# A change to a kernel

A Trainium2 kernel in Tile. Each change is traced through the code before it is run; then its result is given, and at the end why.

## The reference

~~~python
import jax, jax.numpy as jnp
from jax import lax
import numpy as np
D_MODEL = 1024
BATCH = 1
SEQ = 1024
DEPTH = 1
PLE_DIM = 256
POOL_GROUPS = 4
POOL_WIDTH = D_MODEL // 2
POOL_GROUP_DIM = POOL_WIDTH // POOL_GROUPS
POOL_WINDOWS = (2, 4, 8, 16)
MAX_WINDOW = 16
LRU_WIDTH = D_MODEL
LRU_HEADS = 8
LRU_HEAD_DIM = LRU_WIDTH // LRU_HEADS
CONV_WIDTH = 4
LRU_C = 8.0
N_BRANCHES = 2
D_FF = ((8 * D_MODEL // 3 + 255) // 256) * 256
RMS_EPS = 1e-6
IN_COLS = POOL_WIDTH + 2 * LRU_WIDTH + N_BRANCHES * D_MODEL
kernel_name = "hybrid_pool_rglru_gated_block"
def rms_norm(x, g):
    xf = x.astype(jnp.float32)
    return xf * lax.rsqrt(jnp.mean(xf * xf, axis=-1, keepdims=True) + RMS_EPS) * g.astype(jnp.float32)
def causal_multiscale_pool(z, w_grp, scale):
    B, S, _ = z.shape
    zf = z.astype(jnp.float32)
    csum = jnp.cumsum(zf, axis=1)
    csum_pad = jnp.pad(csum, ((0, 0), (MAX_WINDOW, 0), (0, 0)))
    pos = jnp.arange(S)
    outs = []
    for g, w in enumerate(POOL_WINDOWS):
        lo, hi = g * POOL_GROUP_DIM, (g + 1) * POOL_GROUP_DIM
        cur = csum[:, :, lo:hi]
        prev = csum_pad[:, MAX_WINDOW - w:MAX_WINDOW - w + S, lo:hi]
        count = jnp.minimum(pos + 1, w).astype(jnp.float32)[None, :, None]
        outs.append((cur - prev) / count - zf[:, :, lo:hi])
    pooled = jnp.stack(outs, axis=2)
    mixed = jnp.einsum('bsgc,gcd->bsgd', pooled, w_grp.astype(jnp.float32))
    return mixed.reshape(B, S, POOL_WIDTH) * scale.astype(jnp.float32)
def _linear_recurrence_combine(earlier, later):
    a1, b1 = earlier
    a2, b2 = later
    return a1 * a2, a2 * b1 + b2
def rglru_branch(z_x, z_g, conv_w, conv_b, w_rg, b_rg, w_ig, b_ig, lam):
    B, S, _ = z_x.shape
    f32 = jnp.float32
    xc = lax.conv_general_dilated(
        z_x.astype(f32), conv_w.astype(f32)[:, None, :], window_strides=(1,),
        padding=[(CONV_WIDTH - 1, 0)], dimension_numbers=('NWC', 'WIO', 'NWC'),
        feature_group_count=LRU_WIDTH) + conv_b.astype(f32)
    xh = xc.reshape(B, S, LRU_HEADS, LRU_HEAD_DIM)
    r = jax.nn.sigmoid(jnp.einsum('bshi,hij->bshj', xh, w_rg.astype(f32)) + b_rg.astype(f32)).reshape(B, S, LRU_WIDTH)
    ig = jax.nn.sigmoid(jnp.einsum('bshi,hij->bshj', xh, w_ig.astype(f32)) + b_ig.astype(f32)).reshape(B, S, LRU_WIDTH)
    log_a = -LRU_C * r * jax.nn.softplus(-lam.astype(f32))
    a = jnp.exp(log_a)
    mult = jnp.sqrt(jnp.maximum(1.0 - jnp.exp(2.0 * log_a), 0.0))
    mult = jnp.where((jnp.arange(S) == 0)[None, :, None], 1.0, mult)
    b = mult * ig * xc
    _, h = lax.associative_scan(_linear_recurrence_combine, (a, b), axis=1)
    return h * jax.nn.gelu(z_g.astype(f32))
def setup_inputs(seed: int = 0) -> dict:
    key = jax.random.key(seed)
    ks = jax.random.split(key, 32)
    f32 = jnp.float32
    nrm = lambda k, shape, fan_in: jax.random.normal(k, shape, f32) * (fan_in ** -0.5)
    gain = lambda k, shape: 1.0 + 0.02 * jax.random.normal(k, shape, f32)
    small = lambda k, shape: 0.02 * jax.random.normal(k, shape, f32)
    u = jax.random.uniform(ks[14], (DEPTH, LRU_WIDTH), f32, 0.9, 0.999)
    s = u ** (1.0 / LRU_C)
    lru_lambda = jnp.log(s) - jnp.log1p(-s)
    return {
        "x": jax.random.normal(ks[0], (BATCH, SEQ, D_MODEL), f32),
        "p": jax.random.normal(ks[1], (DEPTH, BATCH, SEQ, PLE_DIM), f32),
        "norm1_g": gain(ks[2], (DEPTH, D_MODEL)),
        "w_in": nrm(ks[3], (DEPTH, D_MODEL, IN_COLS), D_MODEL),
        "b_gate": small(ks[4], (DEPTH, N_BRANCHES, D_MODEL)),
        "pool_w": nrm(ks[5], (DEPTH, POOL_GROUPS, POOL_GROUP_DIM, POOL_GROUP_DIM), POOL_GROUP_DIM),
        "pool_scale": 1.0 + 0.1 * jax.random.normal(ks[6], (DEPTH, POOL_WIDTH), f32),
        "pool_proj": nrm(ks[7], (DEPTH, POOL_WIDTH, D_MODEL), POOL_WIDTH),
        "conv_w": nrm(ks[8], (DEPTH, CONV_WIDTH, LRU_WIDTH), CONV_WIDTH),
        "conv_b": small(ks[9], (DEPTH, LRU_WIDTH)),
        "w_rg": nrm(ks[10], (DEPTH, LRU_HEADS, LRU_HEAD_DIM, LRU_HEAD_DIM), LRU_HEAD_DIM),
        "b_rg": small(ks[11], (DEPTH, LRU_HEADS, LRU_HEAD_DIM)),
        "w_ig": nrm(ks[12], (DEPTH, LRU_HEADS, LRU_HEAD_DIM, LRU_HEAD_DIM), LRU_HEAD_DIM),
        "b_ig": small(ks[13], (DEPTH, LRU_HEADS, LRU_HEAD_DIM)),
        "lru_lambda": lru_lambda,
        "lru_proj": nrm(ks[15], (DEPTH, LRU_WIDTH, D_MODEL), LRU_WIDTH),
        "w_out": nrm(ks[16], (DEPTH, D_MODEL, D_MODEL), D_MODEL),
        "norm2_g": gain(ks[17], (DEPTH, D_MODEL)),
        "w_ffn_in": nrm(ks[18], (DEPTH, D_MODEL, 2 * D_FF), D_MODEL),
        "w_ffn_out": nrm(ks[19], (DEPTH, D_FF, D_MODEL), D_FF),
        "ple_norm_g": gain(ks[20], (DEPTH, D_MODEL)),
        "w_ple_gate": nrm(ks[21], (DEPTH, D_MODEL, D_MODEL), D_MODEL),
        "w_ple_proj": nrm(ks[22], (DEPTH, PLE_DIM, D_MODEL), PLE_DIM),
        "final_g": gain(ks[23], (D_MODEL,)),
    }
def reference(x, p, norm1_g, w_in, b_gate, pool_w, pool_scale, pool_proj, conv_w, conv_b,
              w_rg, b_rg, w_ig, b_ig, lru_lambda, lru_proj, w_out, norm2_g, w_ffn_in,
              w_ffn_out, ple_norm_g, w_ple_gate, w_ple_proj, final_g):
    B, S, _ = x.shape
    f32 = jnp.float32
    h = x.astype(f32)
    for i in range(DEPTH):
        u = rms_norm(h, norm1_g[i])
        z = u @ w_in[i].astype(f32)
        z_pool, z_lru, z_gelu, z_gate = jnp.split(
            z, [POOL_WIDTH, POOL_WIDTH + LRU_WIDTH, POOL_WIDTH + 2 * LRU_WIDTH], axis=-1)
        y_pool = causal_multiscale_pool(z_pool, pool_w[i], pool_scale[i]) @ pool_proj[i].astype(f32)
        y_lru = rglru_branch(z_lru, z_gelu, conv_w[i], conv_b[i], w_rg[i], b_rg[i],
                             w_ig[i], b_ig[i], lru_lambda[i]) @ lru_proj[i].astype(f32)
        gates = jax.nn.sigmoid(z_gate.reshape(B, S, N_BRANCHES, D_MODEL) + b_gate[i].astype(f32))
        merged = gates[:, :, 0, :] * y_pool + gates[:, :, 1, :] * y_lru
        h = h + merged @ w_out[i].astype(f32)
        v = rms_norm(h, norm2_g[i])
        g_ff, u_ff = jnp.split(v @ w_ffn_in[i].astype(f32), 2, axis=-1)
        h = h + (jax.nn.silu(g_ff) * u_ff) @ w_ffn_out[i].astype(f32)
        e = p[i].astype(f32) @ w_ple_proj[i].astype(f32)
        ple_gate = jax.nn.sigmoid(rms_norm(h, ple_norm_g[i]) @ w_ple_gate[i].astype(f32))
        h = h + ple_gate * e
    return rms_norm(h, final_g).astype(x.dtype)
_drawn_inputs = setup_inputs
def setup_inputs(seed=0):
    import zlib
    import numpy as np
    out = dict(_drawn_inputs(seed))
    spreads = {}
    factors = {'norm1_g': 5.045,
     'b_gate': 8.0,
     'b_rg': 8.0,
     'b_ig': 8.0,
     'norm2_g': 4.582,
     'ple_norm_g': 8.0,
     'final_g': 2.904}
    for name, (base, spread) in spreads.items():
        noise = np.random.default_rng([zlib.crc32(name.encode()), seed]).standard_normal(out[name].shape)
        drawn = base * np.exp(spread * noise) if base else spread * noise
        out[name] = __import__('jax').numpy.asarray(drawn.astype(out[name].dtype))
    for name, factor in factors.items():
        out[name] = (out[name] * factor).astype(out[name].dtype)
    return out
~~~

## The kernel

This version passes the check below.

~~~python
from collections import deque
from contextlib import ExitStack
import concourse.bass as bass
import concourse.tile as tile
from concourse import mybir
from concourse._compat import with_exitstack
F32 = mybir.dt.float32
BF16 = mybir.dt.bfloat16
F32R = mybir.dt.float32r
AF = mybir.ActivationFunctionType
ALU = mybir.AluOpType
ET = mybir.EngineType
P = 128
D = 1024
T = 1024
H = 512
KD = D // P
DFF = 2816
NJ = DFF // P
PLE = 256
KP = PLE // P
NG = 4
NH = 8
EPS = 1e-6
LRU_C = 8.0
NA = 51
NWARM = 10
NFIRST = 4
NHOLD = 4
CHUNKS = ((0, 3), (3, 7), (7, 11))
AHEAD = 3
LOADS = 2
RATE = 0.5
C_G1, C_BG, C_PS, C_CW, C_CB, C_BR, C_BI, C_LAM, C_G2, C_G3, C_GF = (
    0, 8, 24, 28, 60, 68, 76, 84, 92, 100, 108)
NCONST = 116
PRODUCT = {1: ("A11", "B11", "A"), 2: ("A12", "B21", "B"), 3: ("S4", "B22", "C"),
           4: ("A22", "T4", "A"), 5: ("S1", "T1", "C"), 6: ("S2", "T2", "A"), 7: ("S3", "T3", "A")}
class Unit:
    def __init__(self, wops, emit, post=None, pre=None, us=2.7):
        self.wops, self.emit, self.post, self.pre, self.us = wops, emit, post, pre, us
        self.ahead, self.loads = AHEAD, LOADS
        self.early = None
@with_exitstack
def hybrid_block(ctx: ExitStack, tc: tile.TileContext, xT, pT, vec, w_in, w_rgig, w_pool,
                 w_pproj, w_lru, w_out, w_fin, w_fout, w_pg, w_pp, outT):
    nc = tc.nc
    act, dve, pool, pe = nc.scalar, nc.vector, nc.gpsimd, nc.tensor
    cp = ctx.enter_context(tc.tile_pool(name="cp", bufs=1))
    ap_ = ctx.enter_context(tc.tile_pool(name="ap", bufs=1))
    dp = ctx.enter_context(tc.tile_pool(name="dp", bufs=1, space=bass.MemoryType.DRAM))
    pp = ctx.enter_context(tc.tile_pool(name="pp", bufs=8, space=bass.MemoryType.PSUM))
    ctx.enter_context(tc.manual_schedule(engines={ET.PE, ET.SP, ET.DVE, ET.Activation, ET.Pool}))
    def at(name, dt=F32):
        return ap_.tile([P, T], dt, name=name, tag="a", bufs=NA)
    def ps():
        return pp.tile([P, H], F32, name="ps", tag="ps")
    def spill(name):
        return dp.tile([P, T], F32, name=name, tag=name)
    LOW, HIGH = slice(0, H), slice(H, T)
    def store(out, x):
        pool.dma_start(out, x)
    warm = cp.tile([P, H], BF16, name="warm")
    dve.memset(warm, 1.0)
    wps = ps()
    for _ in range(NWARM):
        pe.matmul(wps, warm[:, :P], warm, start=True, stop=True)
    cv = cp.tile([P, NCONST], F32, name="cv")
    mean = cp.tile([P, 1], F32, name="mean")
    pool.memset(mean, 1.0 / D)
    ident = cp.tile([P, P], F32, name="ident")
    pool.memset(ident, 1.0)
    pool.affine_select(ident, ident, pattern=[[-1, P]], compare_op=ALU.is_equal, fill=0.0, base=0,
                       channel_multiplier=1)
    icnt = cp.tile([P, 16], F32, name="icnt")
    for t in range(16):
        pool.memset(icnt[:, t:t + 1], 1.0 / (t + 1))
    def col(base, i):
        return cv[:, base + i:base + i + 1]
    def hi(op, x):
        act.copy(op[:, :x.shape[1]], x)
    def lo(op, x):
        n = x.shape[1]
        dve.tensor_tensor(op[:, H:H + n], x, op[:, :n].bitcast(F32), ALU.subtract)
    def split(x, name):
        ops = at(name, F32R), at(name, F32R)
        for op, s in zip(ops, (LOW, HIGH)):
            hi(op, x[:, s])
        for op, s in zip(ops, (LOW, HIGH)):
            lo(op, x[:, s])
        return ops
    def split_scaled(x, scale, name):
        ops = at(name, F32R), at(name, F32R)
        for op, s in zip(ops, (LOW, HIGH)):
            act.activation(op[:, :H], x[:, s], AF.Copy, scale=scale)
        for op, s in zip(ops, (LOW, HIGH)):
            dve.scalar_tensor_tensor(op[:, H:], x[:, s], scale, op[:, :H].bitcast(F32), ALU.mult,
                                     ALU.subtract)
        return ops
    class Raw:
        def __init__(self, src):
            self.src, self.tile = src, None
        def load(self):
            if self.tile is None:
                n = self.src.shape[-1]
                self.tile = at("wr")
                nc.sync.dma_start(self.tile[:, :n], self.src)
    class Direct:
        def __init__(self, raw, a, b):
            self.raw, self.a, self.b = raw, a, b
        def load(self):
            self.raw.load()
        def first(self):
            self.x = self.raw.tile[:, self.a:self.b]
            self.op = at("w", F32R)
            hi(self.op, self.x)
        def second(self):
            lo(self.op, self.x)
            del self.x
    class PairOf:
        def __init__(self, src1, src2, shared, j):
            self.r1, self.r2 = Raw(src1), Raw(src2)
            self.shared, self.j = shared, j
            self.n = src1.shape[-1] // 2
        def place(self, name):
            n = self.n
            if name == "S2":
                t = self.shared[self.j // 2]
                return t[:, :n] if self.j % 2 == 0 else t[:, H:H + n]
            r, right = {"A11": (self.r1, 0), "S3": (self.r1, 0), "A12": (self.r1, 1), "S4": (self.r1, 1),
                        "A21": (self.r2, 0), "S1": (self.r2, 0), "A22": (self.r2, 1)}[name]
            return r.tile[:, right * n:(right + 1) * n]
        def operand(self, name):
            if name == "S2" and self.j // 2 not in self.shared:
                self.shared[self.j // 2] = at("s2")
            for f, out, a, b in {"S1": ((dve.tensor_sub, "S3", "A11", "A21"),
                                        (dve.tensor_add, "S1", "A21", "A22")),
                                 "S2": ((dve.tensor_sub, "S2", "A22", "S3"),),
                                 "S4": ((dve.tensor_sub, "S4", "A12", "S2"),)}.get(name, ()):
                f(self.place(out), self.place(a), self.place(b))
            return at("w", F32R), self.place(name)
    class Sum:
        def __init__(self, pair, name):
            self.pair, self.name = pair, name
        def load(self):
            if self.name in ("A11", "A12"):
                self.pair.r1.load()
            else:
                self.pair.r2.load()
        def first(self):
            self.op, self.x = self.pair.operand(self.name)
            hi(self.op, self.x)
        def second(self):
            lo(self.op, self.x)
            del self.x
    def mm3(bank, wop, c, xop, first, last, more=False):
        a, b = wop[:, c * P:(c + 1) * P], wop[:, H + c * P:H + (c + 1) * P]
        pe.matmul(bank, a, xop[:, :H], start=first, stop=False, skip_group_check=more)
        pe.matmul(bank, a, xop[:, H:], start=False, stop=False, skip_group_check=more)
        pe.matmul(bank, b, xop[:, :H], start=False, stop=last, skip_group_check=more)
    def mm6(banks, wop, c, xops, first, last):
        a, b = wop[:, c * P:(c + 1) * P], wop[:, H + c * P:H + (c + 1) * P]
        for w, s, f, e in ((a, LOW, first, False), (a, HIGH, False, False), (b, LOW, False, last)):
            for bank, xop in zip(banks, xops):
                pe.matmul(bank, w, xop[:, s], start=f, stop=e)
    background = deque()
    have = set()
    credit = [0.0]
    def step(g):
        try:
            return next(g)
        except StopIteration:
            background.remove(g)
            return 0.0
    def run_background(us):
        credit[0] = min(credit[0] + us, 3.0)
        waiting = []
        while credit[0] > 0:
            g = next((g for g in list(background)[:2] if g not in waiting), None)
            if g is None:
                return
            cost = step(g)
            if cost is None:
                waiting.append(g)
            else:
                credit[0] -= cost
                if g in background and len(background) > 1 and background[0] is g:
                    background[0], background[1] = background[1], background[0]
    def force(*keys):
        while any(k not in have for k in keys):
            assert background or inserted, keys
            for g in list(background)[:2]:
                step(g)
            while inserted:
                u = inserted.popleft()
                u.emit()
                u.post()
    def finish(g):
        for _ in g:
            pass
    units = []
    inserted = deque()
    def drive():
        wseq, place = [], {}
        for u in units:
            for w in u.wops:
                if id(w) not in place:
                    place[id(w)] = len(wseq)
                    wseq.append(w)
        loaded = made = done = 0
        at_w = -1
        before = None
        def after():
            if before is not None and before.post is not None:
                before.post()
        for u in units:
            while inserted:
                after()
                before = inserted.popleft()
                before.emit()
            after()
            before = u
            if u.early is not None:
                u.early()
            for w in u.wops:
                at_w = max(at_w, place[id(w)])
            last = min(at_w + u.ahead, len(wseq) - 1)
            while loaded < len(wseq) and loaded <= last + 1 + u.loads:
                wseq[loaded].load()
                loaded += 1
            while done < made and done <= last:
                wseq[done].second()
                done += 1
            while made < len(wseq) and made <= last + 1:
                if made - done >= 2:
                    wseq[done].second()
                    done += 1
                wseq[made].first()
                made += 1
            while done <= at_w:
                wseq[done].second()
                done += 1
            if u.pre is not None:
                u.pre()
            run_background(u.us * RATE)
            u.emit()
        after()
    def add_square(x, ss, first):
        if first:
            act.activation(ss, x, AF.Square)
        else:
            sq = at("sq")
            act.activation(sq, x, AF.Square)
            dve.tensor_add(ss, ss, sq)
    class Rstd:
        def __init__(self, ss, t0=0, t1=T):
            self.ss, self.t0, self.t1, self.n = ss, t0, t1, (t1 - t0) // P
        def sums(self, last=None):
            n = self.n
            m = ps()
            for i in range(n):
                t = self.t0 + i * P
                pe.matmul(m[:, i:i + 1], self.ss[:, t:t + P], mean, start=True, stop=last is None)
                if last is not None:
                    pe.matmul(m[:, i:i + 1], last[:, i * P:(i + 1) * P], mean, start=False, stop=True)
            sm = cp.tile([P, 3, 8], F32, name="sm", tag="sm", bufs=3)
            v, r, t = (sm[:, i, :n] for i in range(3))
            dve.tensor_scalar(v, m[:, :n], EPS, None, ALU.add)
            act.activation(t, v, AF.Sqrt)
            dve.reciprocal(r, t)
            dve.tensor_mul(t, r, r)
            dve.tensor_mul(t, t, v)
            dve.tensor_scalar(t, t, -0.5, 1.5, ALU.mult, ALU.add)
            dve.tensor_mul(r, r, t)
            self.v, self.r = v, r
        def spread(self, r=None, keep=True):
            r = self.r if r is None else r
            rep = at("rstd") if keep else None
            for b in range(0, self.n, 4):
                bank = ps()
                n = min(4, self.n - b)
                for i in range(n):
                    pe.matmul(bank[:, i * P:(i + 1) * P],
                              r[:, b + i:b + i + 1].broadcast_to([P, P]), ident, start=True, stop=True)
                if not keep:
                    return bank
                act.copy(rep[:, self.t0 + b * P:self.t0 + (b + n) * P], bank[:, :n * P])
            return rep
    class Acts:
        def __init__(self, nk=4):
            self.op, self.a, self.b, self.done, self.nk = {}, {}, {}, set(), nk
            self.steps = [(n, k, s) for n in ORDER for k, s in
                          [(0, 0)] + [p for k in range(1, nk) for p in ((k, 0), (k - 1, 1))] + [(nk - 1, 1)]]
        def source(self, name, k):
            t = (self.b if name in ("B21", "B22") else self.a)[k]
            return t[:, HIGH if name in ("B22", "T3") else LOW]
        def run(self, name, k, second):
            if (name, k, second) in self.done:
                return
            self.done.add((name, k, second))
            x = self.source(name, k)
            if second:
                lo(self.op[name, k], x)
                return
            a = self.a[k]
            if name == "T1":
                dve.tensor_sub(x, a[:, HIGH], x)
            elif name == "T2":
                b = self.b[k]
                dve.tensor_sub(x, b[:, HIGH], x)
                dve.tensor_sub(a[:, HIGH], b[:, HIGH], a[:, HIGH])
            elif name == "T4":
                dve.tensor_sub(x, self.b[k][:, LOW], x)
            self.op[name, k] = at("x" + name, F32R)
            hi(self.op[name, k], x)
        def make(self, name, part=1.0):
            mine = [s for s in self.steps if s[0] == name]
            for s in mine[:-int(-len(mine) * part // 1)]:
                self.run(*s)
    ORDER = ("B11", "T1", "T2", "B21", "T3", "B22", "T4")
    QS = (1, 5, 6, 2, 7, 3, 4)
    def strassen(acts, pairs, out_of, pre=None, nk=4, last=None, groups=None):
        ws = []
        banks = {}
        outs = {}
        n = len(pairs)
        groups = groups or [3] + [2] * ((n - 6) // 2) + [3]
        for size in groups:
            shared = {}
            ws += [PairOf(*p, shared, j) for j, p in enumerate(pairs[len(ws):len(ws) + size])]
        def unit(i, q, where, j, size):
            wname, xname, bname = PRODUCT[q]
            w = Sum(ws[i], wname)
            def emit():
                if (i, bname) not in banks:
                    banks[i, bname] = ps()
                bank = banks[i, bname]
                first = q in (1, 2, 5)
                for k in range(nk):
                    mm3(bank, w.op, k, acts.op[xname, k], first and k == 0, k == nk - 1,
                        not first)
            def post():
                if i not in outs:
                    outs[i] = out_of(i)
                outs[i](q, banks[i, bname])
            u = Unit([w], emit, post, us=0.68 * nk)
            if pre is not None and where == 0:
                u.pre = lambda: pre(q, j, size)
            elif last is not None and where == len(groups) - 1:
                u.pre = lambda: last(q, j, size)
            return u
        i = 0
        for where, size in enumerate(groups):
            units.extend(unit(i + j, q, where, j, size) for q in QS for j in range(size))
            i += size
    def some_operands(acts, k, names):
        for name in names:
            if name == "T2":
                acts.run("T1", k, 0)
                acts.run("T1", k, 1)
            acts.run(name, k, 0)
            yield {"T1": 0.7, "T2": 1.4, "T4": 0.7}.get(name, 0.1)
            yield None
            acts.run(name, k, 1)
            yield 0.7
    def prepare(acts):
        def pre(q, j, size):
            at_q = QS.index(q)
            if j == 0:
                acts.make(ORDER[at_q])
            if at_q + 1 < len(ORDER):
                acts.make(ORDER[at_q + 1], part=(j + 1) / size)
        return pre
    class Plain:
        def __init__(self, then1, then2):
            self.then = then1, then2
            self.z, self.left = None, {2, 3}
        def __call__(self, q, bank):
            if self.z is None:
                self.z = at("z"), at("z")
            self.left.discard(q)
            z1, z2 = self.z
            if q == 1:
                act.copy(z1[:, LOW], bank)
            elif q == 2:
                dve.tensor_add(z1[:, LOW], z1[:, LOW], bank)
            elif q == 6:
                act.copy(z1[:, HIGH], bank)
            elif q == 3:
                dve.tensor_add(z1[:, HIGH], z1[:, HIGH], bank)
            elif q == 5:
                act.copy(z2[:, HIGH], bank)
            elif q == 7:
                dve.tensor_add(z2[:, HIGH], z2[:, HIGH], bank)
            else:
                act.copy(z2[:, LOW], bank)
                self.then[1](z2)
            if q in (2, 3) and not self.left:
                self.then[0](z1)
    ps_raw = [at("pr") for _ in range(KP)]
    xk = [at("x") for _ in range(KD)]
    wpp_ops = [Direct(Raw(w_pp[m]), 0, PLE) for m in range(KD)]
    act.dma_start(cv, vec)
    for k in range(KD):
        nc.sync.dma_start(xk[k], xT[k])
    for k in range(KP):
        nc.sync.dma_start(ps_raw[k], pT[k])
        wpp_ops[k].load()
    for k in range(KP, KD):
        wpp_ops[k].load()
    ss1 = at("ss")
    for k in range(KD):
        add_square(xk[k], ss1, k == 0)
    pops = [(at("p", F32R), at("p", F32R)) for _ in ps_raw]
    for k in range(KP):
        for i in (0, 1):
            for f in (hi, lo):
                f(pops[k][i], ps_raw[k][:, (LOW, HIGH)[i]])
        wpp_ops[k].first()
        wpp_ops[k].second()
    for w in wpp_ops[KP:]:
        w.first()
        w.second()
    e_spill = [spill(f"e{m}") for m in range(KD)]
    norm1 = Rstd(ss1)
    state = {}
    def ple_unit(m):
        banks = []
        w = wpp_ops[m]
        def emit():
            if m == 0:
                norm1.sums()
            banks.extend((ps(), ps()))
            for k in range(KP):
                if k == 1 and m == 2:
                    state["rstd1"] = norm1.spread()
                for bank, xop in zip(banks, pops[k]):
                    mm3(bank, w.op, k, xop, k == 0, k == KP - 1)
        def post():
            e = at("e")
            act.copy(e[:, LOW], banks[0])
            act.copy(e[:, HIGH], banks[1])
            store(e_spill[m], e)
        u = Unit([], emit, post)
        if m < 2:
            u.ahead, u.loads = -2, 6
        else:
            u.ahead = min(2 * m - 4, AHEAD)
        return u
    beside = [ple_unit(m) for m in range(NFIRST, KD)]
    for m in range(NFIRST):
        units.append(ple_unit(m))
    xa = Acts()
    def normed(x, g):
        dve.scalar_tensor_tensor(x, x, g, state["rstd1"], ALU.mult, ALU.mult)
    prepare_x = prepare(xa)
    def pre_z(q, j, size):
        if q == 1 and j:
            for k in (2 * j - 2, 2 * j - 1):
                normed(xk[4 + k], col(C_G1, 4 + k))
                xa.b[k] = xk[4 + k]
        prepare_x(q, j, size)
        if q == 4:
            have.add("xa")
    sc = cp.tile([P, 8, NH], F32, name="sc")
    e_, d_, s_, s2, acc, mx, nsp, psp = (sc[:, i, :] for i in range(8))
    def softplus():
        while "xa" not in have:
            yield None
        lam = cv[:, C_LAM:C_LAM + NH]
        act.activation(e_, lam, AF.Abs)
        act.activation(e_, e_, AF.Exp, scale=-1.0)
        pool.tensor_scalar(d_, e_, 2.0, None, ALU.add)
        yield None
        dve.reciprocal(d_, d_)
        pool.tensor_mul(s_, e_, d_)
        pool.tensor_mul(s2, s_, s_)
        pool.tensor_scalar(acc, s2, 1.0 / 17, 1.0 / 15, ALU.mult, ALU.add)
        for q in (13, 11, 9, 7, 5, 3, 1):
            pool.tensor_mul(acc, acc, s2)
            pool.tensor_scalar(acc, acc, 1.0 / q, None, ALU.add)
        pool.tensor_mul(acc, acc, s_)
        pool.tensor_scalar(mx, lam, -1.0, 0.0, ALU.mult, ALU.max)
        pool.tensor_add(acc, acc, acc)
        pool.tensor_add(acc, acc, mx)
        pool.tensor_scalar(nsp, acc, -LRU_C, None, ALU.mult)
        pool.tensor_scalar(psp, acc, LRU_C, None, ALU.mult)
        yield 0.4
    def kept_operands(a, b, out, k, key):
        acts = Acts(1)
        acts.a[0], acts.b[0] = a, b
        for name in ORDER:
            acts.run(name, 0, 0)
            yield {"T1": 0.7, "T2": 1.4, "T4": 0.7}.get(name, 0.1)
            yield None
            acts.run(name, 0, 1)
            store(out[name, k], acts.op.pop((name, 0)).bitcast(F32))
            yield 0.7
        have.add((key, k))
    class Loaded:
        def __init__(self, src, key, k0, n, order, begin, step):
            self.src, self.key, self.k0, self.op = src, key, k0, {}
            self.order, self.begin, self.step, self.units = order, begin, step, 0
        def load_some(self, every=False):
            n = len(self.order) if every else int((self.units - self.begin) / self.step) + 1
            self.units += 1
            for name, k in self.order[len(self.op):max(n, 0)]:
                force((self.key, self.k0 + k))
                self.op[name, k] = at("l" + name, F32R)
                nc.sync.dma_start(self.op[name, k].bitcast(F32), self.src[name, self.k0 + k])
    gl_spill = [spill(f"gl{c}") for c in range(NH)]
    y_spill = [spill(f"y{c}") for c in range(NH)]
    g_spill = [spill(f"g{i}") for i in range(16)]
    m_spill = [spill(f"mx{i}") for i in range(NG)]
    def chain(c, z):
        while "xa" not in have:
            yield None
        if c % 2:
            for _ in range(5):
                yield None
        xc = at("xc")
        act.activation(xc, z, AF.Identity, scale=col(C_CW, 3 * NH + c), bias=col(C_CB, c))
        yield None
        for j in (2, 1, 0):
            d = 3 - j
            dve.scalar_tensor_tensor(xc[:, d:], z[:, :T - d], col(C_CW, j * NH + c), xc[:, d:],
                                     ALU.mult, ALU.add)
            if j == 2:
                wr = at("wrg")[:, :2 * P]
                nc.sync.dma_start(wr, w_rgig[c])
            yield 1.3
        w = at("wrgo", F32R)
        xo = {0: at("xc0", F32R)}
        hi(w, wr)
        hi(xo[0], xc[:, LOW])
        yield None
        lo(w, wr)
        lo(xo[0], xc[:, LOW])
        yield 1.1
        r, ig = at("r"), at("ig")
        def half(h):
            banks = []
            def emit():
                banks.extend((ps(), ps()))
                for i in (0, 1):
                    mm3(banks[i], w, i, xo[h], True, True)
            def post():
                s = (LOW, HIGH)[h]
                act.activation(r[:, s], banks[0], AF.Sigmoid, bias=col(C_BR, c))
                act.activation(ig[:, s], banks[1], AF.Sigmoid, bias=col(C_BI, c))
                have.add(("rg", c, h))
            return Unit([], emit, post)
        yield None
        inserted.append(half(0))
        xo[1] = at("xc1", F32R)
        hi(xo[1], xc[:, HIGH])
        yield None
        lo(xo[1], xc[:, HIGH])
        yield 0.7
        yield None
        inserted.append(half(1))
        while ("rg", c, 1) not in have:
            yield None
        th, q = at("th"), at("q")
        act.activation(th, r, AF.Tanh, scale=psp[:, c:c + 1])
        act.activation(r, r, AF.Exp, scale=nsp[:, c:c + 1])
        act.activation(q, r, AF.Square)
        dve.tensor_mul(ig, ig, xc)
        yield 1.2
        yield None
        dve.scalar_tensor_tensor(th, q, 1.0, th, ALU.add, ALU.mult)
        dve.tensor_scalar(th, th, 0.0, None, ALU.max)
        yield 1.9
        act.activation(th, th, AF.Sqrt)
        pool.memset(th[:, 0:1], 1.0)
        while ("gl", c) not in have:
            yield None
        gl = at("gl")
        nc.sync.dma_start(gl, gl_spill[c])
        yield None
        dve.tensor_mul(ig, ig, th)
        yield 1.2
        dve.tensor_tensor_scan(ig, r, ig, 0.0, ALU.mult, ALU.add)
        yield 2.3
        dve.tensor_mul(ig, ig, gl)
        yield 1.2
        store(y_spill[c], ig)
        have.add(("y", c))
    wpo = {}
    def pooling(gi, z):
        while "xa" not in have:
            yield None
        w = 2 << gi
        cur = z
        for i in range(gi + 1):
            d = 1 << i
            nxt = at("ws")
            pool.tensor_copy(nxt[:, :d], cur[:, :d])
            dve.tensor_add(nxt[:, d:], cur[:, d:], cur[:, :T - d])
            cur = nxt
            yield 1.3
        wr = at("wrp")[:, :P]
        nc.sync.dma_start(wr, w_pool[:, gi * P:(gi + 1) * P])
        dve.tensor_mul(cur[:, :w], cur[:, :w], icnt[:, :w])
        dve.tensor_sub(cur[:, :w], cur[:, :w], z[:, :w])
        dve.scalar_tensor_tensor(cur[:, w:], cur[:, w:], 1.0 / w, z[:, w:], ALU.mult, ALU.subtract)
        yield 1.6
        wo = at("wpo", F32R)
        xo = {0: at("pl0", F32R)}
        hi(wo, wr)
        hi(xo[0], cur[:, LOW])
        yield None
        lo(wo, wr)
        lo(xo[0], cur[:, LOW])
        yield 0.9
        mx_ = at("mx")
        def half(h):
            bank = []
            def emit():
                bank.append(ps())
                mm3(bank[0], wo, 0, xo[h], True, True)
            def post():
                act.activation(mx_[:, (LOW, HIGH)[h]], bank[0], AF.Copy, scale=col(C_PS, gi))
                if h == 1:
                    store(m_spill[gi], mx_)
                    have.add(("mx", gi))
            return Unit([], emit, post)
        yield None
        inserted.append(half(0))
        xo[1] = at("pl1", F32R)
        hi(xo[1], cur[:, HIGH])
        yield None
        lo(xo[1], cur[:, HIGH])
        yield 0.7
        yield None
        inserted.append(half(1))
        yield 0.1
    ZP, ZL, ZG, ZS = 0, 4, 12, 20
    def then(i):
        def lru(z):
            background.append(chain(i - ZL, z))
            if i == ZL + NH - 1:
                background.append(begin_mixed())
        def pool_(z):
            background.append(pooling(i, z))
        def gelu(z):
            act.activation(z, z, AF.Gelu_apprx_tanh)
            store(gl_spill[i - ZG], z)
            have.add(("gl", i - ZG))
        def gate(z):
            act.activation(z, z, AF.Sigmoid, bias=col(C_BG, i - ZS))
            store(g_spill[i - ZS], z)
        return gate if i >= ZS else gelu if i >= ZG else lru if i >= ZL else pool_
    zs = []
    rest = [(ZS + i, ZS + i + 1) for i in range(0, 16, 2)]
    rest[1:1] = [(ZP, ZP + 1)]
    rest[3:3] = [(ZP + 2, ZP + 3)]
    for c in range(0, NH, 2):
        zs += [(ZL + c, ZL + c + 1), (ZG + c, ZG + c + 1)] + rest[:2]
        rest = rest[2:]
    zs += rest
    background.append(softplus())
    def last_z(q, j, size):
        if q == 6:
            have.add("free")
    strassen(xa, [(w_in[a], w_in[b]) for a, b in zs],
             lambda i: Plain(then(zs[i][0]), then(zs[i][1])), pre_z, last=last_z)
    def early():
        for k in range(4):
            normed(xk[k], col(C_G1, k))
            xa.a[k] = xk[k]
            xa.run("B11", k, 0)
            if k:
                xa.run("B11", k - 1, 1)
        xa.run("B11", 3, 1)
    units[NFIRST].early = early
    for i, u in enumerate(beside):
        units.insert(NFIRST + 1 + 2 * i, u)
    def plain(srcs, nk, xs_of, done, pre=None, side=1, order=None, ahead=AHEAD):
        order = order or range(nk)
        mine = {}
        for m, src in enumerate(srcs):
            raws = Raw(src)
            banks = {}
            parts = [(a, min(a + 4, nk)) for a in range(0, nk, 4)]
            for a, b in parts:
                w = Direct(raws, a * P, b * P)
                def emit(m=m, w=w, a=a, b=b, banks=banks):
                    if a == 0:
                        banks[m] = ps(), ps()
                    xs = xs_of()
                    for k in order[a:b]:
                        mm6(banks[m], w.op, k % 4, xs[k], k == order[0], k == order[-1])
                def post(m=m, b=b, banks=banks):
                    if b == nk:
                        done(m, banks[m])
                def before(m=m, a=a):
                    if pre is not None:
                        pre(m, a)
                mine[m, a] = Unit([w], emit, post, before, us=1.36 * (b - a))
        seq = [(m, a) for a, b in parts for m in range(side)]
        seq += [(m, a) for m in range(side, len(srcs)) for a, b in parts]
        for u in mine.values():
            u.ahead = ahead
        units.extend(mine[i] for i in seq)
    mixed, ys = {}, {}
    t0 = {}
    gate_of = {}
    def load_gate(i):
        gate_of[i] = at("g")
        nc.sync.dma_start(gate_of[i], g_spill[i])
    def reload(src, into, key, name):
        x = at(name)
        nc.sync.dma_start(x, src)
        yield None
        yield None
        ops = into[key] = at(name, F32R), at(name, F32R)
        hi(ops[0], x[:, LOW])
        hi(ops[1], x[:, HIGH])
        yield None
        lo(ops[0], x[:, LOW])
        lo(ops[1], x[:, HIGH])
        have.add((name, "op", key))
        yield 1.4
    def begin_mixed():
        while "free" not in have or any(("mx", g) not in have for g in range(NG)):
            yield None
        for gi in range(NG):
            background.append(reload(m_spill[gi], mixed, gi, "mx"))
        load_gate(0)
    def pre_pproj(m, a):
        if m == 0:
            force(*[("y", c) for c in range(NH)], *[("mx", "op", g) for g in range(NG)])
            for c in range(NH):
                background.append(reload(y_spill[c], ys, c, "y"))
        if m + 1 < KD:
            load_gate(m + 1)
    def done_pproj(m, banks):
        g = gate_of.pop(m)
        for b, s in zip(banks, (LOW, HIGH)):
            dve.tensor_mul(g[:, s], g[:, s], b)
        t0[m] = g
    plain([w_pproj[m] for m in range(KD)], NG, lambda: mixed, done_pproj, pre_pproj)
    ms = {}
    def pre_lru(m, a):
        if m == 0 and a == 0:
            force(*[("y", "op", c) for c in range(4)])
            load_gate(8)
        if m == 0 and a == 4:
            force(*[("y", "op", c) for c in range(4, NH)])
        if a == 0 and m + 1 < KD:
            load_gate(8 + m + 1)
    def done_lru(m, banks):
        g = gate_of.pop(8 + m)
        for b, s in zip(banks, (LOW, HIGH)):
            dve.tensor_mul(g[:, s], g[:, s], b)
        dve.tensor_add(g, g, t0.pop(m))
        ms[m] = split(g, "m")
    plain([w_lru[m] for m in range(KD)], KD, lambda: ys, done_lru, pre_lru, 2)
    h_spill = [spill(f"h{m}") for m in range(KD)]
    va = Acts()
    xr = {}
    def load_xr(m):
        xr[m] = at("xr")
        nc.sync.dma_start(xr[m], xT[m])
    def pre_out(m, a):
        if a == 0:
            if m == 0:
                state["ss2"] = at("ss")
                state["rep1"] = norm1.spread()
                load_xr(0)
            if m + 1 < KD:
                load_xr(m + 1)
    def residual(m):
        def then(z):
            h = xr.pop(m)
            for b, s in zip(z, (LOW, HIGH)):
                dve.tensor_add(h[:, s], h[:, s], b)
            store(h_spill[m], h)
            v = at("v")
            dve.scalar_tensor_tensor(v, h, col(C_G2, m), state["rep1"], ALU.mult, ALU.mult)
            if m % 2 == 0:
                va.a[m // 2] = v
                background.append(some_operands(va, m // 2, ("B11", "T1")))
            else:
                va.b[m // 2] = v
                background.append(some_operands(va, m // 2, ("T2",)))
            add_square(h, state["ss2"], m == 0)
            if m == KD - 1:
                state["norm2"] = Rstd(state["ss2"])
        return then
    plain([w_out[m] for m in range(KD)], KD, lambda: ms, lambda m, banks: residual(m)(banks), pre_out, 2)
    f_spill = [spill(f"f{j}") for j in range(NJ)]
    prepare_v = prepare(va)
    def pre_fin(q, j, size):
        prepare_v(q, j, size)
        if q == 5 and j == 0:
            state["norm2"].sums()
            n2 = state["norm2"]
            ratio = cp.tile([P, 8], F32, name="ratio")
            dve.reciprocal(ratio, norm1.r)
            dve.tensor_mul(ratio, ratio, n2.r)
            state["ratio"] = ratio
        if q == 7 and j == 0:
            state["rep2"] = state["norm2"].spread(state["ratio"])
        if q == 4:
            have.add("va")
    class Gated:
        def __init__(self, j):
            self.j, self.g, self.u, self.left = j, None, None, 7
        def __call__(self, q, bank):
            if self.g is None:
                self.g, self.u = at("fg"), at("fu")
            g, u = self.g, self.u
            if q == 1:
                act.copy(g[:, LOW], bank)
            elif q == 2:
                dve.tensor_add(g[:, LOW], g[:, LOW], bank)
            elif q == 6:
                act.copy(g[:, HIGH], bank)
            elif q == 3:
                dve.tensor_add(g[:, HIGH], g[:, HIGH], bank)
            elif q == 5:
                act.copy(u[:, HIGH], bank)
            elif q == 7:
                dve.tensor_add(u[:, HIGH], u[:, HIGH], bank)
            else:
                dve.tensor_mul(u[:, LOW], bank, state["rep2"][:, LOW])
            self.left -= 1
            if not self.left:
                background.append(self.last())
        def last(self):
            while "va" not in have:
                yield None
            rep, g, u = state["rep2"], self.g, self.u
            dve.tensor_mul(g, g, rep)
            act.activation(g, g, AF.Silu)
            dve.tensor_mul(u[:, HIGH], u[:, HIGH], rep[:, HIGH])
            yield 1.9
            yield None
            dve.tensor_mul(u, u, g)
            f_tile[self.j] = u
            yield 1.2
            if self.j % 2:
                k = self.j // 2
                background.append(kept_operands(f_tile.pop(2 * k), f_tile.pop(2 * k + 1), f_spill, k, "f"))
    f_tile = {}
    f_spill = {(n, k): dp.tile([P, T], F32, name=f"f{n}_{k}", tag=f"f{n}_{k}")
               for n in ORDER for k in range(NJ // 2)}
    hs, v2 = {}, {}
    class Residual:
        def __init__(self, c, i):
            self.c, self.i, self.left = c, i, [4, 3]
            if c == 0:
                for m in (2 * i, 2 * i + 1):
                    hs[m] = at("h")
        def __call__(self, q, bank):
            h = hs[2 * self.i], hs[2 * self.i + 1]
            if self.c == 1 and q == 2:
                self.h = at("hr"), at("hr")
                for t in (0, 1):
                    nc.sync.dma_start(self.h[t], h_spill[2 * self.i + t])
            for t, s in {1: ((0, LOW),), 2: ((0, LOW),), 6: ((0, HIGH),), 3: ((0, HIGH),),
                         5: ((1, HIGH),), 7: ((1, HIGH),), 4: ((1, LOW),)}[q]:
                if self.c == 0 and q in (1, 5, 6, 4):
                    act.copy(h[t][:, s], bank)
                else:
                    dve.tensor_add(h[t][:, s], h[t][:, s], bank)
                self.left[t] -= 1
                if not self.left[t] and self.c == 1:
                    dve.tensor_add(h[t], h[t], self.h[t])
                if not self.left[t] and self.c == len(CHUNKS) - 1:
                    complete.append(2 * self.i + t)
                    if "room" in have:
                        some_v2()
    complete = deque()
    def some_v2():
        while complete:
            done_fout(complete.popleft())
    def done_fout(m):
        if "ss3" not in state:
            state["ss3"] = at("ss")
            first = True
        else:
            first = False
        v2[m] = split_scaled(hs[m], col(C_G3, m), "v2")
        add_square(hs[m], state["ss3"], first)
    chunks = [Loaded(f_spill, "f", k0, k1 - k0, [(n, k) for n in ORDER for k in range(k1 - k0)],
                     4 if k0 == 0 else 3, 1.1 if k0 == 0 else 0.8) for k0, k1 in CHUNKS]
    def next_chunk(c):
        def last(q, j, size):
            if c < len(CHUNKS):
                chunks[c].load_some()
                return
            if q == QS[3]:
                have.add("room")
            if "room" in have and complete:
                done_fout(complete.popleft())
        return last
    strassen(va, [(w_fin[j], w_fin[NJ + j]) for j in range(NJ)], Gated, pre_fin,
             last=next_chunk(0))
    for c, (k0, k1) in enumerate(CHUNKS):
        def pre_fout(q, j, size, c=c):
            chunks[c].load_some()
        strassen(chunks[c], [(w_fout[2 * i, :, k0 * 2 * P:k1 * 2 * P],
                              w_fout[2 * i + 1, :, k0 * 2 * P:k1 * 2 * P]) for i in range(KD // 2)],
                 lambda i, c=c: Residual(c, i), pre_fout, k1 - k0, next_chunk(c + 1), [2, 2])
    def run_all():
        while background:
            for g in list(background)[:2]:
                step(g)
    es = {}
    def load_e(m):
        es[m] = at("e")
        nc.sync.dma_start(es[m], e_spill[m])
    def ple_gate(m, s, bank, ss, last=False):
        hm = hs[m][:, s]
        g = state["gp"] = at("pg")
        g = g[:, :H]
        dve.tensor_mul(g, bank, state["rstd3"][:, s])
        act.activation(g, g, AF.Sigmoid)
        some()
        dve.tensor_mul(g, g, es[m][:, s])
        dve.tensor_add(hm, hm, g)
        if m == 0:
            act.activation(ss[:, s], hm, AF.Square)
        else:
            sq = at("sq")[:, :H]
            act.activation(sq, hm, AF.Square)
            some()
            if last:
                return sq
            dve.tensor_add(ss[:, s], ss[:, s], sq)
    def put_out(rstd4, m, s):
        hm = hs[m][:, s]
        dve.scalar_tensor_tensor(hm, hm, col(C_GF, m), rstd4, ALU.mult, ALU.mult)
        nc.sync.dma_start(outT[m, :, s], hm)
    todo = deque()
    def some():
        if todo:
            put_out(*todo.popleft())
    def pre_pg(m, a):
        if m == 0 and a == 0:
            run_all()
            state["ss4"] = at("ss4")
            load_e(0)
            load_e(1)
        elif a == 0 and m + 1 < KD:
            load_e(m + 1)
        if m == 0 and a == 4:
            state["norm3"] = Rstd(state["ss3"])
            state["norm3"].sums()
    def done_pg(m, banks):
        if "rstd3" not in state:
            state["rstd3"] = state["norm3"].spread()
        for b, s in zip(banks, (LOW, HIGH)):
            ple_gate(m, s, b, state["ss4"])
    plain([w_pg[m] for m in range(KD - NHOLD)], KD, lambda: v2, done_pg, pre_pg, 3,
          (0, 1, 2, 3, 4, 6, 5, 7), 8)
    tails = {}
    for m in range(KD - NHOLD, KD):
        r = Raw(w_pg[m])
        tails[m] = Direct(r, 0, H), Direct(r, H, T)
    halves = {}
    for p, s in enumerate((LOW, HIGH)):
        for m in range(KD - NHOLD, KD):
            bank = []
            def emit(p=p, m=m, bank=bank):
                bank.append(ps())
                for k in range(KD):
                    if p == 1 and m == KD - NHOLD + 1 and k == 1:
                        halves[0] = Rstd(state["ss4"], 0, H)
                        halves[0].sums()
                    mm3(bank[0], tails[m][k // 4].op, k % 4, v2[k][p], k == 0, k == KD - 1)
                if p == 1 and m == KD - NHOLD + 1:
                    rep = halves[0].spread(keep=False)
                    todo.extend((rep, i, LOW) for i in range(KD))
            def post(p=p, m=m, s=s, bank=bank):
                end = p == 1 and m == KD - 1
                sq = ple_gate(m, s, bank[0], state["ss4"], end)
                if not end:
                    some()
                    return
                while todo:
                    some()
                n4 = Rstd(state["ss4"], H, T)
                n4.sums(sq)
                rep = n4.spread(keep=False)
                for i in range(KD):
                    put_out(rep, i, HIGH)
            def pre(p=p, m=m):
                if p == 0 and m + 1 < KD:
                    load_e(m + 1)
            u = Unit(list(tails[m]), emit, post, pre, us=5.4)
            u.ahead = 8
            units.append(u)
    drive()
def kernel(**inputs):
    import numpy as np
    import concourse.bacc as bacc
    from concourse.bass_utils import run_bass_kernel_spmd
    a = {k: np.asarray(v) for k, v in inputs.items()}
    def cols(v):
        return v.reshape(-1, P).T
    def tiles(w):
        k, m = w.shape
        return np.ascontiguousarray(
            w.reshape(k // P, P, m // P, P).transpose(2, 1, 0, 3)).reshape(m // P, P, k)
    vec = np.concatenate([
        cols(a["norm1_g"][0]), cols(a["b_gate"][0].reshape(-1)), cols(a["pool_scale"][0]),
        cols(a["conv_w"][0].reshape(-1)), cols(a["conv_b"][0]), cols(a["b_rg"][0].reshape(-1)),
        cols(a["b_ig"][0].reshape(-1)), cols(a["lru_lambda"][0]), cols(a["norm2_g"][0]),
        cols(a["ple_norm_g"][0]), cols(a["final_g"])], axis=1)
    def pairs(w):
        return w.reshape(KD // 2, 2, P, -1).transpose(1, 0, 2, 3).reshape(D, -1)
    blocks = [2 * k + i for k0, k1 in CHUNKS for i in (0, 1) for k in range(k0, k1)]
    arrays = {
        "xT": a["x"][0].T.reshape(KD, P, T),
        "pT": a["p"][0, 0].T.reshape(KP, P, T),
        "vec": vec,
        "w_in": tiles(a["w_in"][0]),
        "w_rgig": np.concatenate([a["w_rg"][0], a["w_ig"][0]], axis=2),
        "w_pool": a["pool_w"][0].transpose(1, 0, 2).reshape(P, NG * P),
        "w_pproj": tiles(a["pool_proj"][0]),
        "w_lru": tiles(a["lru_proj"][0]),
        "w_out": tiles(a["w_out"][0]),
        "w_fin": tiles(pairs(a["w_ffn_in"][0])),
        "w_fout": tiles(a["w_ffn_out"][0].reshape(NJ, P, D)[blocks].reshape(DFF, D)),
        "w_pg": tiles(a["w_ple_gate"][0]),
        "w_pp": tiles(a["w_ple_proj"][0]),
    }
    arrays = {k: np.ascontiguousarray(v) for k, v in arrays.items()}
    nc = bacc.Bacc("TRN2", target_bir_lowering=False, num_devices=1)
    args = [nc.dram_tensor(k, v.shape, F32, kind="ExternalInput").ap() for k, v in arrays.items()]
    args.append(nc.dram_tensor("outT", (KD, P, T), F32, kind="ExternalOutput").ap())
    with tile.TileContext(nc) as tc:
        hybrid_block(tc, *args)
    r = run_bass_kernel_spmd(nc, [arrays], core_ids=[0])
    got = np.asarray(r.results[0]["outT"])
    return np.ascontiguousarray(got.reshape(D, T).T).reshape(1, T, D)
~~~

## The check

Each version is built for the chip and then run in the instruction-level simulator with its race detector on. The run must end, and the outputs must be finite and agree with the reference within bounds. A version can fail by a data race, a semaphore race, a deadlock, NaN or inf, wrong values, a read of memory that it has not written, or a refusal by the build. The simulator fills memory that was never written with NaN and refuses most reads of bytes that still belong to an earlier tile. Tile gives a tile its slot at its first write; tiles of one tag take their slots in the order in which the code first writes them, while other ready work may be reordered; a deadlock over slots is found when the kernel is built.

## Change 1, to the kernel above

~~~diff
--- before.py
+++ after.py
@@ -24,7 +24,7 @@
 EPS = 1e-6
 LRU_C = 8.0
 NA = 51
-NWARM = 10
+NWARM = 52
 NFIRST = 4
 NHOLD = 4
 CHUNKS = ((0, 3), (3, 7), (7, 11))
@@ -62,9 +62,11 @@
         pool.dma_start(out, x)
     warm = cp.tile([P, H], BF16, name="warm")
     dve.memset(warm, 1.0)
-    wps = ps()
-    for _ in range(NWARM):
-        pe.matmul(wps, warm[:, :P], warm, start=True, stop=True)
+    def keep_warm(n):
+        wps = ps()
+        for _ in range(n):
+            pe.matmul(wps, warm[:, :P], warm, start=True, stop=True)
+    keep_warm(NWARM)
     cv = cp.tile([P, NCONST], F32, name="cv")
     mean = cp.tile([P, 1], F32, name="mean")
     pool.memset(mean, 1.0 / D)
@@ -255,17 +257,25 @@
     class Rstd:
         def __init__(self, ss, t0=0, t1=T):
             self.ss, self.t0, self.t1, self.n = ss, t0, t1, (t1 - t0) // P
+        def first_sums(self):
+            m = ps()
+            for i in range(self.n):
+                t = self.t0 + i * P
+                pe.matmul(m[:, i:i + 1], self.ss[:, t:t + P], mean, start=True, stop=True)
+            self.sm = cp.tile([P, 3, 8], F32, name="sm", tag="sm", bufs=3)
+            dve.tensor_scalar(self.sm[:, 0, :self.n], m[:, :self.n], EPS, None, ALU.add)
         def sums(self, last=None):
             n = self.n
-            m = ps()
-            for i in range(n):
-                t = self.t0 + i * P
-                pe.matmul(m[:, i:i + 1], self.ss[:, t:t + P], mean, start=True, stop=last is None)
-                if last is not None:
-                    pe.matmul(m[:, i:i + 1], last[:, i * P:(i + 1) * P], mean, start=False, stop=True)
-            sm = cp.tile([P, 3, 8], F32, name="sm", tag="sm", bufs=3)
-            v, r, t = (sm[:, i, :n] for i in range(3))
-            dve.tensor_scalar(v, m[:, :n], EPS, None, ALU.add)
+            if last is None:
+                self.first_sums()
+            else:
+                m = ps()
+                for i in range(n):
+                    pe.matmul(m[:, i:i + 1], last[:, i * P:(i + 1) * P], mean, start=True, stop=True)
+                keep_warm(5)
+            v, r, t = (self.sm[:, i, :n] for i in range(3))
+            if last is not None:
+                dve.tensor_add(v, v, m[:, :n])
             act.activation(t, v, AF.Sqrt)
             dve.reciprocal(r, t)
             dve.tensor_mul(t, r, r)
@@ -975,6 +985,10 @@
                 if p == 1 and m == KD - NHOLD + 1:
                     rep = halves[0].spread(keep=False)
                     todo.extend((rep, i, LOW) for i in range(KD))
+                if p == 1 and m == KD - 1:
+                    halves[1] = Rstd(state["ss4"], H, T)
+                    halves[1].first_sums()
+                    keep_warm(9)
             def post(p=p, m=m, s=s, bank=bank):
                 end = p == 1 and m == KD - 1
                 sq = ple_gate(m, s, bank[0], state["ss4"], end)
@@ -983,9 +997,8 @@
                     return
                 while todo:
                     some()
-                n4 = Rstd(state["ss4"], H, T)
-                n4.sums(sq)
-                rep = n4.spread(keep=False)
+                halves[1].sums(sq)
+                rep = halves[1].spread(keep=False)
                 for i in range(KD):
                     put_out(rep, i, HIGH)
             def pre(p=p, m=m):
~~~

### Trace

1. The diff, hunk by hunk.
   - `NWARM` goes from 10 to 52: a trip count of PE matmuls.
   - The warm-up becomes `keep_warm(n)`. Each call takes one `ps()` tile (tag "ps", 8 slots, one 2 KiB bank each) and writes it n times from `warm`.
   - `Rstd.first_sums` is new: one "ps" tile `m`, one "sm" tile (3 slots) kept as `self.sm`, and `v = m + EPS`.
   - `sums(last)` with `last` given makes a "ps" tile from `last` alone, calls `keep_warm(5)`, and adds `m` into `v`.
   - The emit of unit p=1, m=7 creates `halves[1]` over columns 512 to 1023, then runs `first_sums()` and `keep_warm(9)`.
   - The final post uses `halves[1]` where it built `n4`.

2. `keep_warm(52)` at the start. The operands are `warm[:, :P]` (128x128 bf16) and `warm` (128x512 bf16), and the output is 512 fp32 columns, exactly one bank. `dve.memset(warm, 1.0)` comes first, and Tile orders the reads behind it. Every trip has `start=True, stop=True`, so trips 1, 26 and 52 each overwrite and leave no group open. No engine reads the tile, so its release depends only on PE. `warm` has its own name and tag in `cp` with one slot, so nothing takes its bytes before the late calls. The function is defined after `ps` and `warm`, and every call comes later. Only time is added.

3. `sums()` with `last` None, used by norm1, norm2, norm3 and `halves[0]`. `first_sums` writes columns i = 0..7 (or 0..3) of `m`, each with `start=True, stop=True`. Does a later `start` destroy an earlier column of the same bank? The Trainium skill's PSUM page states that a first-matmul flag clears the written bits of the bank and not its data. No closed column is added to again, so column 0 survives until `dve.tensor_scalar` reads `m[:, :n]`. Then `v, r, t` are three rows of `self.sm`: `v` is written in `first_sums`, `t` by Sqrt, and `r` by the reciprocal before it is read. This is the old sequence cut in two, with the same instructions in the same order.

4. "sm" slots. First writes in order are norm1, norm2, norm3, `halves[0]`, `halves[1]`: five tiles over three slots. norm1's `r` is last read by `dve.reciprocal(ratio, norm1.r)` in `pre_fin`, long before `halves[0]` is made. norm2's is last read in that same pre, in `dve.tensor_mul(ratio, ratio, n2.r)`, before `halves[1]` is made. The new place of the fifth allocation is earlier than `n4`'s was, but every release it can need lies earlier still.

5. The data read by `halves[1].first_sums()`. Are all rows m = 0..6 already in `ss4[:, HIGH]` at that point? `drive` calls `after()` before the next unit's emit, so the post of p=1, m=6 is issued before the emit of p=1, m=7. That post passes `end=False`, so `ple_gate` reaches `dve.tensor_add(ss[:, s], ss[:, s], sq)` instead of returning early. For m = 0..3, `done_pg` wrote both halves, m=0 by Square directly. At m=7, `if last: return sq` leaves `ss` untouched. So `ss4[:, HIGH]` holds seven squares and does not change afterwards, and `sq` holds the eighth. Column i=0 reads `ss[:, 512:640]` and i=3 reads `ss[:, 896:1024]`; `last[:, 0:128]` through `last[:, 384:512]` match them token for token.

6. The split sum. Old: one PSUM group of two matmuls, then EPS. New: `v = m1 + EPS`, then `dve.tensor_add(v, v, m[:, :n])`. EPS enters once, and `mean` = 1/1024 applies to both parts. The add has one PSUM input and one SBUF input, inside the PSUM page's limit of one PSUM tensor input on VectorE. The in-place `v` has identical input and output patterns. Only fp32 rounding can differ.

7. PSUM slots at the end; can the extra banks starve? In emit p=1, m=5, `rep` is taken and eight `todo` entries refer to it. `some()` runs three times in the post of m=5 and three in that of m=6. So during the emit of m=7 two entries remain and `rep` is live. That emit adds bank 7, the `first_sums` tile and the `keep_warm(9)` tile; bank 6 was already read by DVE in an issued post. Live: at most `rep`, bank 6, bank 7, `m`, `wps`, which is five of eight.

8. The final post. `ple_gate` for m=7 runs `some()` twice, emptying `todo`, so the last reader of `rep` is issued before `halves[1].sums(sq)`. That then takes `m`, `wps` and the spread bank. Counting every "ps" tile from `rep` on gives `rep`, bank 6, bank 7, `m`, `wps`, `m`, `wps`, spread: eight tiles. Even strict rotation would not return to `rep`'s slot.

9. Cross-engine waiting. On PE: matmuls of m=7, `first_sums` (needs the DVE add of m=6), nine warm matmuls, `last` matmuls (need the ACT Square of m=7), five warm matmuls, spread (needs `r`). On DVE: `v = m + EPS` (needs `first_sums`), the multiplies of m=7, two `put_out`, the add into `v`, then the Newton steps. Could DVE's early `tensor_scalar` block something PE needs before `first_sums`? What PE needs there is the m=6 add, issued earlier on DVE. Every wait points backwards in issue order, so no cycle forms.

10. Bank conflicts. `keep_warm` writes its own tile while DVE reads `m`, and two live PSUM tiles never share a bank. When `wps` takes over a freed bank, Tile makes the write follow the earlier readers. `sq` is a [P, 512] view of a live "a" tile; its read by PE is tracked and its slot is held until then, as with `n4.sums(sq)`.

11. Weighing. The riskiest new access is the early read of `ss4[:, HIGH]` in the emit of m=7; the `after()` call before each emit, together with `if last: return sq`, makes the two parts complete and disjoint. Slots, operands and wait order all close. The forecast is that the version passes with values equal up to rounding.

Verdict before the run: it passes the check (chance of passing: 95 in 100).

### Result

The version passed the check.

## Why change 1 passed

A near version gave wrong values:

~~~text
output 0 (1, 1024, 1024): relative error 1.130e+00 (under 2e-2 is asked for); farthest at (0, 732, 207): -41.39986801147461 for -12.244365692138672
~~~

From that version to this one:

~~~diff
--- before.py
+++ after.py
@@ -259,8 +259,10 @@
             self.ss, self.t0, self.t1, self.n = ss, t0, t1, (t1 - t0) // P
         def first_sums(self):
-            self.m = ps()
+            m = ps()
             for i in range(self.n):
                 t = self.t0 + i * P
-                pe.matmul(self.m[:, i:i + 1], self.ss[:, t:t + P], mean, start=True, stop=True)
+                pe.matmul(m[:, i:i + 1], self.ss[:, t:t + P], mean, start=True, stop=True)
+            self.sm = cp.tile([P, 3, 8], F32, name="sm", tag="sm", bufs=3)
+            dve.tensor_scalar(self.sm[:, 0, :self.n], m[:, :self.n], EPS, None, ALU.add)
         def sums(self, last=None):
             n = self.n
@@ -268,12 +270,11 @@
                 self.first_sums()
             else:
+                m = ps()
                 for i in range(n):
-                    pe.matmul(self.m[:, i:i + 1], last[:, i * P:(i + 1) * P], mean, start=False,
-                              stop=True, skip_group_check=True)
+                    pe.matmul(m[:, i:i + 1], last[:, i * P:(i + 1) * P], mean, start=True, stop=True)
                 keep_warm(5)
-            m = self.m
-            sm = cp.tile([P, 3, 8], F32, name="sm", tag="sm", bufs=3)
-            v, r, t = (sm[:, i, :n] for i in range(3))
-            dve.tensor_scalar(v, m[:, :n], EPS, None, ALU.add)
+            v, r, t = (self.sm[:, i, :n] for i in range(3))
+            if last is not None:
+                dve.tensor_add(v, v, m[:, :n])
             act.activation(t, v, AF.Sqrt)
             dve.reciprocal(r, t)
~~~

The riskiest place is the sum of squares for columns 512 to 1023, now formed in two parts with other matmuls between. The PSUM skill page gives the deciding rule: a first-matmul flag clears the written bits of the whole 2 KiB bank in the quadrants written, not the data, and a later matmul without the flag overwrites where the bit is clear.

The near version kept one bank. `first_sums` ran `start=True` on columns 0 to 3, so the last of these left only column 3's bit set. The later `start=False` matmuls then replaced columns 0 to 2 with the eighth square alone and added only in column 3. The mean came out too small and the output too large. Token 732 lies in 640 to 767, column 1, and -41.40 for -12.24 is about 3.4 times too large, as the loss of seven squares in eight would likely give.

In these sums the passing version never adds to a closed column: `pe.matmul(m[:, i:i + 1], last[:, i * P:(i + 1) * P], mean, start=True, stop=True)` fills a fresh bank, and `dve.tensor_add(v, v, m[:, :n])` joins the parts. The kernel before the change was protected because each column's second matmul came before the next column's `start=True`.

The trace in hindsight. The forecast was right. Step 3 decided it, with "No closed column is added to again" resting on the bits-not-data rule; step 6 completed it by placing the join on VectorE with EPS counted once. The recounts hold: seven squares in `ss4` before the emit of m=7, six `some()` calls leaving two entries, eight "ps" tiles from `rep` to the last spread, five "sm" tiles over three slots. The pass settles the doubts over slots and wait order in steps 4 and 7 to 9 for the build and the simulator; a chip run was not run.

To carry over. When a change separates the opening and the adding matmuls of several column groups in one PSUM bank and the same quadrants, check whether another group's `start=True` in that bank and those quadrants falls between them, since it clears their written bits.
